# A change to a kernel

A Trainium2 kernel in Tile. Each change is traced through the code before it is run; then its result is given, and at the end why.

## The inputs

From the reference program:

~~~python
D_MODEL = 1024
BATCH = 1
SEQ = 256
DEPTH = 1
ATTN_HEADS = 8
HEAD_DIM = D_MODEL // 16
ATTN_WIDTH = ATTN_HEADS * HEAD_DIM
ROPE_DIM = HEAD_DIM // 4
ROPE_THETA = 500000.0
MOBA_BLOCK = 256
MOBA_TOP_K = 3
QUERY_CHUNK = 64
POOL_WINDOWS = (2, 4, 8, 16)
POOL_GROUPS = len(POOL_WINDOWS)
POOL_WIDTH = D_MODEL // 2
POOL_GROUP_DIM = POOL_WIDTH // POOL_GROUPS
N_BRANCHES = 2
IN_WIDTH = 3 * ATTN_WIDTH + POOL_WIDTH + N_BRANCHES * D_MODEL
D_FF = 2816
CONV_WIDTH = 3
EPS = 1e-6
NEG_INF = -1e30
MIX_WIDTH = D_MODEL
CONV_CH = MIX_WIDTH // 2
RWKV_CH = MIX_WIDTH - CONV_CH
RWKV_HEAD = 64
RWKV_HEADS = RWKV_CH // RWKV_HEAD
CONV_WIDTH_2 = 31
LORA_W = 64
LORA_A = 64
LORA_G = 128
RWKV_PROJ = 3 * RWKV_CH + LORA_W + LORA_A + LORA_G
IN_PROJ = 2 * CONV_CH + RWKV_PROJ
RWKV_SPLITS = [RWKV_CH, 2 * RWKV_CH, 3 * RWKV_CH, 3 * RWKV_CH + LORA_W, 3 * RWKV_CH + LORA_W + LORA_A]
PEER_HEADS = 8
PEER_NKEYS = 128
PEER_EXPERTS = PEER_NKEYS * PEER_NKEYS
PEER_DQ = 256
def setup_inputs(seed=0):
    out = dict(first_inputs(seed))
    for name, value in second_inputs(seed + 1).items():
        if name != "x":
            out[name + "_2"] = value
    return out
def setup_inputs(seed=0):
    import zlib
    import numpy as np
    out = dict(_drawn_inputs(seed))
    spreads = {}
    factors = {'norm_mix_g': 4.576,
     'b_gate': 2.944,
     'q_norm_g': 8.0,
     'k_norm_g': 8.0,
     'norm_ffn_g': 3.805,
     'conv_b': 3.99,
     'ada_b_2': 3.942,
     'norm_mix_g_2': 7.234,
     'conv_dw_b_2': 64.0,
     'conv_ln_w_2': 64.0,
     'conv_ln_b_2': 64.0,
     'rwkv_w2_2': 35.688,
     'rwkv_a0_2': 5.326,
     'rwkv_k_k_2': 41.128,
     'rwkv_k_a_2': 5.36,
     'rwkv_gn_w_2': 64.0,
     'rwkv_gn_b_2': 64.0,
     'norm_ffn_g_2': 64.0,
     'final_g_2': 8.066,
     'conv_dw_w_2': 4.813,
     'rwkv_w0_2': 7.643,
     'peer_w_q_2': 8.0,
     'peer_sub_keys_2': 8.0,
     'peer_u_2': 8.0,
     'peer_v_2': 8.0}
    for name, (base, spread) in spreads.items():
        noise = np.random.default_rng([zlib.crc32(name.encode()), seed]).standard_normal(out[name].shape)
        drawn = base * np.exp(spread * noise) if base else spread * noise
        out[name] = __import__('jax').numpy.asarray(drawn.astype(out[name].dtype))
    for name, factor in factors.items():
        out[name] = (out[name] * factor).astype(out[name].dtype)
    return out
~~~

## The kernel

This version passes the check below. Parts that the changes do not touch are left out, as marked.

~~~python
from contextlib import ExitStack
import numpy as np
import concourse.bass as bass
import concourse.tile as tile
from concourse import mybir
F32 = mybir.dt.float32
F32R = mybir.dt.float32r
BF16 = mybir.dt.bfloat16
F16 = mybir.dt.float16
U32 = mybir.dt.uint32
AF = mybir.ActivationFunctionType
OP = mybir.AluOpType
AX = mybir.AxisListType
PSUM = bass.MemoryType.PSUM
T = 256
D = 1024
KD = 8
EPS = 1e-6
C = 64
NEG = -1e30
UP = 2.0 ** 15
ATT = (3, 1.5, 2, 3)
EARLY = 5
EARLY_2 = 3
EARLY_Q = 3
SPREAD_2 = 1
SPREAD_Q = 0.1
MUL_POOL = False
SUM_POOL = False
LO_POOL = False
TURN = 4.5
GATE_AFTER = 5
RMS_LAG = 2
RMS_LAG_2 = .5
RMS_LAG_Q = 0.6
NORM_2 = "dddddddd"
# ... lines 37 to 43 stand in the diff
MAN_E = ""
COST = (0.8, 1.6, 1, 1.2)
TAPS_PE = ()
TAPS_N = 4
TAPS_WAIT = 0.5
LAST = 1
LATE = 2
ADA_LAG = 2
ADA_PIN = 3
ADA_Q = 'sync'
ADA_1 = 40
WARM_CHAIN = 3
WARM_LEVEL = 0
WARM_GN = 2
WARM_NORM = 0
BG_QKV = 0
LO_QKV = 0
BG_MIXERS = 0
LO_MIXERS = 0.1
BG_GATES = 0.75
LO_GATES = 0
BG_BRANCHES = 0
LO_BRANCHES = 0.25
BG_OUT = 0.5
LO_OUT = 0
BG_FFN = 0.15
LO_FFN = 0
BG_DOWN = 1.05
LO_DOWN = 0
BG_SECOND = 0
LO_SECOND = 0
BG_QUERIES = 1.2
LO_QUERIES = 0.33
BG_EXPERTS = 0.6
LO_EXPERTS = 0
PACE = dict(qkv=(BG_QKV, LO_QKV), mixers=(BG_MIXERS, LO_MIXERS), gates=(BG_GATES, LO_GATES), branches=(BG_BRANCHES, LO_BRANCHES), out=(BG_OUT, LO_OUT), ffn=(BG_FFN, LO_FFN), down=(BG_DOWN, LO_DOWN), second=(BG_SECOND, LO_SECOND), queries=(BG_QUERIES, LO_QUERIES), experts=(BG_EXPERTS, LO_EXPERTS))
RAW, AHEAD = 2, 3
VECS = [
    ("norm_mix_g", 8), ("b_gate", 16), ("pool_scale", 4), ("norm_ffn_g", 8),
    ("conv_w", 132), ("conv_b", 44), ("ada_b_2", 48), ("norm_mix_g_2", 8),
    ("conv_dw_w_2", 124), ("conv_dw_b_2", 4), ("conv_ln_w_2", 4), ("conv_ln_b_2", 4),
    ("rwkv_mu_2", 14), ("rwkv_w0_2", 4), ("rwkv_a0_2", 4), ("rwkv_k_k_2", 4),
    ("rwkv_k_a_2", 4), ("rwkv_r_k_2", 4), ("rwkv_gn_w_2", 4), ("rwkv_gn_b_2", 4),
    ("norm_ffn_g_2", 8),
]
VOFF, _n = {}, 0
for _name, _w in VECS:
    VOFF[_name] = (_n, _w)
    _n += _w
NVEC = _n
def shape_constants():
    p = np.arange(128)
    c = np.arange(64)
    out = []
    def put(name, a):
# ... lines 99 to 134 left out
TWO = 2
# ... lines 136 to 149 left out
class Kern:
    def __init__(self, ctx, tc, a, out, stop=None, dbg=None):
        self.tc, self.nc, self.a, self.out = tc, tc.nc, a, out
        self.stop, self.dbg = stop, dbg or {}
        e = ctx.enter_context
        self.cp = e(tc.tile_pool(name="const", bufs=1))
        self.wp = e(tc.tile_pool(name="weights", bufs=1))
        self.ctx = ctx
# ... lines 158 to 163 left out
        self.turn = {}
# ... lines 165 to 195 left out
    def slot(self, tag, bufs, shape, dt):
        more = self.extra[tag] if self.extra else 0
        n = self.turn.get(tag, 0) % (bufs + more)
        self.turn[tag] = (n + 1) % (bufs + more)
# ... lines 200 to 204 left out
    def prepare(self, depth):
        while len(self.ahead) < depth:
# ... lines 207 to 223 left out
            for i in range(cut):
                at = slice(i * w, i * w + w)
                self.split(hi[:, at], lo[:, at], raw[:, u * 1024 + i * w:u * 1024 + i * w + w], pool)
# ... lines 227 to 236 left out
    def manual(self, scope, engines):
        names = dict(D=mybir.EngineType.DVE, A=mybir.EngineType.Activation, P=mybir.EngineType.Pool, T=mybir.EngineType.PE)
        if engines:
            scope.enter_context(self.tc.manual_schedule(engines={names[e] for e in engines}))
    def rest(self):
        for _, f in self.bg:
            f()
        self.bg = []
    def at(self, delay, f):
        self.n_due += 1
        self.due.append((self.now + delay, self.n_due, f))
# ... lines 248 to 257 left out
    def flow(self, steps, then=None):
        d = next(steps, None)
        if d is not None:
            self.at(d, lambda: self.flow(steps, then))
        elif then:
            then()
    def mm3(self, out, w, x, start, stop):
        mm = self.nc.tensor.matmul
        n = len(w)
        for k in range(n):
            mm(out, w[k][0], x[k][0], start=start and k == 0, stop=False)
            mm(out, w[k][0], x[k][1], start=False, stop=False)
        for k in range(n):
            mm(out, w[k][1], x[k][0], start=False, stop=stop and k == n - 1)
    def linears(self, xs, late=0, bank=None):
        bank = bank or self.mm_bank
        T = xs[0][-1].shape[-1]
        e = len(xs) - late
        if late:
            first = [bank()[:, :T] for _ in range(2)]
# ... lines 278 to 286 left out
    def linear(self, xs, out, first=True, last=True):
        n, k = len(xs), 0
        while k < n:
# ... lines 290 to 292 left out
            at = [slice(b * 128, (b + 1) * 128) for b in range(self.pos, self.pos + m)]
            if self.cur[1] is None:
                for j in range(m):
                    self.nc.tensor.matmul(out, self.cur[0][:, at[j]], xs[k + j][2], start=first and k + j == 0,
                                          stop=last and k + j + 1 == n)
            else:
                w = [tuple(h[:, b] for h in self.cur) for b in at]
# ... lines 300 to 303 left out
    def mm_bank(self, tag="mm"):
        bufs = 2 if self.second else 4
        return self.ps.tile([128, 512], F32, tag=tag, name=tag, bufs=bufs)
    def small(self):
        return self.mm_bank("sm")
    def rms_begin(self):
        self.rms_ps = self.small()[:, 0:2]
    def rms_add(self, x, k, delay=1, pool=False, only=False):
# ... lines 312 to 316 left out
        ps = self.rms_ps
# ... lines 318 to 320 left out
                                      start=(k == 0 or only) and tt == 0, stop=k == KD - 1, skip_group_check=True)
        self.at(delay, f)
    def rms_end(self, r=None):
        if r is None:
            r = self.act.tile([128, 2], F32, tag="rstd", name="rstd", bufs=2)
        self.rsqrt(r, self.rms_ps, 0)
        return r
    def warm(self, p, n):
        for i in range(n):
            self.nc.tensor.matmul(p[:, 0:T], self.zero, self.zero[:, 0:1].to_broadcast([128, 256]), start=True, stop=True)
    def spread(self, r, warm=0):
        p = self.small()[:, :T]
        self.warm(p, warm)
        for tt in range(2):
            self.nc.tensor.matmul(p[:, tt * 128:tt * 128 + 128], r[:, tt:tt + 1].to_broadcast([128, 128]),
                                  self.c("ident"), start=True, stop=True)
        return p
    def rsqrt(self, out, src, e):
        self.nc.scalar.activation(out, src, AF.Sqrt, bias=self.eps[:src.shape[0], e:e + 1])
        self.nc.vector.reciprocal(out, out)
    def save(self, name, t):
        if name in self.dbg:
            self.nc.sync.dma_start(self.dbg[name], t)
    def run(self):
        tc, nc, cp = self.tc, self.nc, self.cp
        self.keep = cp.tile([128, 256], F32, name="keep")
        self.eps = cp.tile([128, 4], F32, name="eps")
        self.u3 = [cp.tile([128, KD, T + 2], F32R, name=n) for n in ("u3hi", "u3lo")]
        self.qe = cp.tile([128, EARLY_Q, T], F32, name="qe")
        self.mod = cp.tile([128, 48], F32, name="mod")
        self.xd = tc.dram_tile([128, 2, D], F32, name="xd")
        self.mean = cp.tile([128, 1], F32, name="mean")
        nc.vector.memset(self.mean, 1.0 / D)
        self.zero = cp.tile([128, 128], BF16, name="zero")
        nc.vector.memset(self.zero, 0.0)
        for i, v in enumerate((EPS, 1e-24, 1e-5, 64e-5)):
            nc.vector.memset(self.eps[:, i:i + 1], v)
        with ExitStack() as s:
            cp2 = s.enter_context(tc.tile_pool(name="const2", bufs=1))
            self.cst = cp2.tile([128, NCONST - 256], F32, name="cst")
            self.vec = cp2.tile([128, NVEC], F32, name="vec")
            self.x = cp2.tile([128, KD, T], F32, name="x")
            self.gs = cp2.tile([128, 2, KD], F32, name="gs")
            self.sums = cp2.tile([128, 2], F32, name="sums")
            self.rstd2 = cp2.tile([128, 2], F32, name="rstd2")
            with ExitStack() as s1:
                self.ps = s1.enter_context(tc.tile_pool(name="ps1", bufs=1, space=PSUM))
                more = s1.enter_context(tc.tile_pool(name="weights2", bufs=1))
                self.extra = {"pool": more, "raw": 2, "whi": 2, "wlo": 2}
                self.act = s1.enter_context(tc.tile_pool(name="act1", bufs=1))
                self.manual(s1, MAN_1)
                self.block1()
            self.save("x1", self.x)
            self.save("mod", self.mod)
# ... lines 375 to 381 stand in the diff
                self.save("x2", self.x)
                if self.stop == 2:
                    return
        with ExitStack() as s:
            self.peer(s)
    def ada_begin(self):
        nc = self.nc
        cb = self.act.tile([128, D], F32, name="cb")
        nc.gpsimd.tensor_copy(cb[:, 0:1], self.pin)
        nc.scalar.dma_start(cb, bass.AP(tensor=self.a["c_2"].tensor, offset=self.a["c_2"].offset,
                                        ap=[[0, 128], [1, D]]))
        nc.scalar.activation(cb, cb, AF.Silu)
        mraw = self.act.tile([128, 48], F32, name="mraw")
        ws = {}
        def step(m):
            def f():
                if m < ADA_1:
                    w = ws[m] = self.act.tile([128, D], F32, tag="ada", name="ada", bufs=ADA_LAG + 1)
                    if m < ADA_PIN:
                        nc.gpsimd.tensor_copy(w[:, 0:1], self.pin)
                    getattr(nc, ADA_Q).dma_start(w, self.a["ada_w_2"][m])
                n = m - ADA_LAG
                if n >= 0:
                    junk = self.act.tile([128, D], F32, tag="junk", name="junk", bufs=1)
                    last = nc.vector.scalar_tensor_tensor(junk, ws.pop(n), 1.0, cb, op0=OP.mult, op1=OP.mult,
                                                          accum_out=mraw[:, n:n + 1])
                if n in (15, ADA_1 - 1):
                    at = slice(0, 16) if n == 15 else slice(16, ADA_1)
                    nc.vector.tensor_add(self.mod[:, at], mraw[:, at], self.v("ada_b_2")[:, at])
                if n == 15:
                    self.gain(0)
                    with self.tc.issue_after(last.ins):
                        nc.vector.tensor_copy(self.mod[:, ADA_1:], self.v("ada_b_2")[:, ADA_1:])
            return f
        self.bg = [(1, step(m)) for m in range(ADA_1 + ADA_LAG)]
    def ada_rest(self, free, sums):
        nc, n = self.nc, 48 - ADA_1
        cb, junk = free[:, 0:D], free[:, D:2 * D]
        room = [free[:, i:i + D] for i in range(2 * D, free.shape[1] - D + 1, D)]
        nc.scalar.dma_start(cb, bass.AP(tensor=self.a["c_2"].tensor, offset=self.a["c_2"].offset,
                                        ap=[[0, 128], [1, D]]))
        nc.scalar.activation(cb, cb, AF.Silu)
        def step(m):
            if m < n:
                nc.sync.dma_start(room[m % len(room)], self.a["ada_w_2"][ADA_1 + m])
            if m >= 2:
                nc.vector.scalar_tensor_tensor(junk, room[(m - 2) % len(room)], 1.0, cb, op0=OP.mult, op1=OP.mult,
                                               accum_out=sums[:, m - 2:m - 1])
            if m == n + 1:
                at = self.mod[:, ADA_1:]
                nc.vector.tensor_add(at, at, sums)
        return [(1, lambda m=m: step(m)) for m in range(n + 2)]
    def gain(self, i):
        mod = self.mod.rearrange("p (a b) -> p a b", a=6)
# ... lines 436 to 452 left out
    def block1(self):
# ... lines 454 to 475 left out
        with ExitStack() as sm:
            self.mix = sm.enter_context(tc.tile_pool(name="mix", bufs=1))
            with ExitStack() as sa:
                self.att = sa.enter_context(tc.tile_pool(name="att", bufs=1))
                self.attention(gq)
                self.mixers(hx)
            self.branches(sm.enter_context(tc.tile_pool(name="branch", bufs=1)))
        with ExitStack() as sf:
            self.ffn(sf.enter_context(tc.tile_pool(name="ffn", bufs=1)))
    def attention(self, gq):
# ... lines 486 to 490 left out
        for g in range(3):
            ps = [self.mm_bank() for _ in range(2)]
# ... lines 493 to 510 left out
            for tt in range(2):
# ... lines 512 to 536 left out
                def turn(g=g, tt=tt, qn=qn):
                    pt = self.mm_bank("sm")
# ... lines 539 to 542 left out
                self.at(TURN + tt, turn)
# ... lines 544 to 554 left out
        def scores(h):
            pr, hp = divmod(h, 2)
            sl = slice(hp * 64, hp * 64 + 64)
            pS = self.mm_bank("sm")
            nc.tensor.matmul(pS[:, 0:128], qT[sl, pr, 0:128], kT[sl, pr, 0:128], start=True, stop=True)
            nc.tensor.matmul(pS[:, 128:384], qT[sl, pr, 128:256], kT[sl, pr, 0:256], start=True, stop=True)
            S = act.tile([128, 384], F32, tag="S", name="S", bufs=3)
            nc.vector.scalar_tensor_tensor(S, pS[:, 0:384], 0.125, cm, op0=OP.mult, op1=OP.add)
            mx = act.tile([128, 4], F32, tag="mx", name="mx", bufs=4)
            for tt, (a, b) in enumerate(parts):
                nc.vector.tensor_reduce(mx[:, tt:tt + 1], S[:, a:b], axis=AX.X, op=OP.max, negate=True)
                nc.scalar.activation(S[:, a:b], S[:, a:b], AF.Exp, bias=mx[:, tt:tt + 1],
                                     accum_out=mx[:, 2 + tt:3 + tt])
            nc.vector.reciprocal(mx[:, 2:4], mx[:, 2:4])
            for tt, (a, b) in enumerate(parts):
                nc.vector.tensor_scalar(S[:, a:b], S[:, a:b], mx[:, 2 + tt:3 + tt], None, op0=OP.mult)
            keep[h] = S
            if h == GATE_AFTER:
                self.gate_b = act.tile([128, 384], F32, tag="S", name="S", bufs=3)[:, 0:16]
                nc.gpsimd.tensor_copy(self.gate_b, self.v("b_gate"))
        def turned(h):
            pP = self.mm_bank("sm")
# ... lines 577 to 581 left out
        def values(pr):
            po = self.mm_bank("sm")[:, :T]
# ... lines 584 to 590 left out
        for h in range(8):
            first = ATT[0] + ATT[1] * h
            self.at(first, lambda h=h: scores(h))
            self.at(first + ATT[2], lambda h=h: turned(h))
            if h % 2:
                self.at(first + ATT[3], lambda h=h: values(h // 2))
    def mixers(self, hx):
# ... lines 598 to 606 left out
        for g in range(4):
# ... lines 608 to 615 left out
                nx = act.tile([128, 16 + T], F32, tag="ps", name="pacc", bufs=4)
# ... lines 617 to 625 left out
            def f(g=g, cur=cur):
                pm = self.mm_bank("sm")[:, :T]
# ... lines 628 to 632 left out
            self.at(3, f)
# ... lines 634 to 667 left out
        for m, ps in zip(range(KD), self.linears(mx, LATE)):
# ... lines 669 to 672 left out
    def ffn(self, act):
# ... lines 674 to 702 left out
        for ft in range(22):
            ps = self.mm_bank().rearrange("p (a t) -> p a t", a=2)
            for i in range(2):
# ... lines 706 to 709 left out
                elif ft == 1 and i == 0:
                    nc.scalar.copy(rb, self.spread(rs))
                    after(0, first)
                    for k in range(KD):
                        self.at(.5 + k * .5, lambda k=k: norm(k))
# ... lines 715 to 719 left out
        for m, ps in zip(range(KD), self.linears(vx, LATE)):
# ... lines 721 to 759 left out
    def norms(self, i, src, dst, lag, n):
        nc = self.nc
        rb = self.act.tile([128, T], F32, tag="nrb", name="nrb", bufs=1)
        def ready():
# ... lines 764 to 770 left out
            self.at(lag[1], normalise)
        def normalise():
            nc.scalar.copy(rb, self.spread(self.rstd2, WARM_NORM))
            at = rb, self.gs[:, i], self.mod[:, 24 * i:24 * i + 8]
            if i:
                self.modulated(*at, *(d[:, :, :T] for d in dst), NORM_Q)
            else:
                self.modulated_whole(*at, dst, NORM_2)
        self.lo_rate = LO_NORM_Q if i else LO_NORM_2
        self.at(lag[0], ready)
        xs = [(src[0][:, k], src[1][:, k]) for k in range(KD)]
        turn = iter(range(n))
        bank = lambda: self.two_banks()[:, 0] if next(turn) < 2 else self.mm_bank()
        for m, ps in zip(range(n), self.linears(xs, LATE, bank)):
            yield m, ps, rb
    def two_banks(self, warm=0):
        p = self.ps.tile([128, 2, 512], F32, tag="two", name="two", bufs=TWO)
# ... lines 788 to 796 left out
    def block2(self, rstd):
# ... lines 798 to 840 left out
        for (kind, m), ps in zip(PROJ, projections()):
# ... lines 842 to 845 left out
            if kind == "a":
                self.shifted = nc.vector.tensor_tensor(self.cy[:, m, 30:], ps, cb.pop(m), op=OP.mult)
                taps = self.taps_act if m in TAPS_ACT else self.taps_pe if m in TAPS_PE else self.taps_dve
                self.at(.5, lambda m=m, taps=taps: self.flow(taps(m), self.taps_done))
# ... lines 850 to 855 left out
            if m == 13:
                self.at(.5, lambda: self.flow(self.low_rank()))
            elif kind == "k":
                self.at(.5, lambda m=m - 4: self.key_norm(m))
            elif kind == "r":
                self.at(.5, lambda m=m: self.flow(self.heads(m), self.chunks_ready))
            elif kind == "v":
                self.at(.5, lambda m=m - 8: self.flow(self.values2(m), self.chunks_ready))
        for half in range(2):
# ... lines 865 to 870 left out
            for m in range(KD):
# ... lines 872 to 876 left out
                if half:
                    self.rms_add(x[:, m], m, RMS_LAG_Q if m == KD - 1 else 1)
                    self.scaled(m, gs[:, 1, m:m + 1], n3)
                    if m % 4 == 3:
                        self.at(1, lambda m=m: self.by_tokens(m // 4))
        for m, ps, rb in self.norms(1, n3, self.u3, (RMS_LAG_Q, SPREAD_Q), EARLY_Q):
            self.early(ps, rb, self.qe[:, m])
        self.tick(0, True)
    def by_tokens(self, g):
        nc = self.nc
        xt = self.kr.rearrange("p a b c -> p (a b c)").rearrange("p (t d) -> p t d", t=2)
        for tt in range(2):
            pt = self.mm_bank("sm")
# ... lines 890 to 895 left out
    def low_rank(self):
# ... lines 897 to 914 left out
        for m in range(0, 4, 2):
            p = self.mm_bank("sm")
# ... lines 917 to 924 left out
    def key_norm(self, m):
# ... lines 926 to 928 left out
        if m == 3:
            self.at(.5, self.key_sums)
    def key_sums(self):
# ... lines 932 to 944 left out
        self.at(.5, lambda: self.flow(self.key_scale(rb)))
    def key_scale(self, rb):
        nc = self.nc
        for m in range(0, 4, 2):
            p = self.mm_bank("sm").rearrange("p (a t) -> p a t", a=2)
# ... lines 950 to 961 left out
    def heads(self, m):
        nc, act = self.nc, self.act
        mm = nc.tensor.matmul
        half = [slice(0, 64), slice(64, 128)]
        four = lambda t: t.rearrange("p (c t) -> p c t", c=4)
        two = lambda t: t.rearrange("p (b s) -> p b s", b=2)
# ... lines 968 to 978 left out
        p = self.mm_bank("sm").rearrange("p (c k s) -> p c k s", c=4, k=2)
        pb = self.mm_bank("sm")[:, :T]
        for c in range(4):
            mm(p[:, c], beb[:, c], kr[:, :, c * C:c * C + C], start=True, stop=True)
# ... lines 983 to 989 left out
        mm(pb, self.c("ones64"), bonus, start=True, stop=True)
# ... lines 991 to 1001 left out
        for lv in range(1, 6):
            p = self.two_banks(WARM_LEVEL)
            self.quads(lambda c, h, b, i: mm(p[h, b, i * C:i * C + C], A[h, c], cut(W, c, h), start=True, stop=True))
            X = act.tile([128, T], F32, tag="X", name="X", bufs=4)
            nc.scalar.copy(two(X), self.by4(p))
# ... lines 1007 to 1009 left out
            self.quads(lambda c, h, b, i: mm(p[h, b, i * C:i * C + C], cut(X, c, h), cut(Wt, c, h), start=True, stop=True))
            nc.vector.tensor_tensor(two(Wt), two(Wt), self.by4(p), op=OP.subtract)
# ... lines 1012 to 1017 left out
    def values2(self, m):
        nc, act = self.nc, self.act
        mm = nc.tensor.matmul
        half = [slice(0, 64), slice(64, 128)]
        four = lambda t: t.rearrange("p (c t) -> p c t", c=4)
        two = lambda t: t.rearrange("p (b s) -> p b s", b=2)
# ... lines 1024 to 1030 left out
        nc.scalar.copy(two(kp), self.by4(p))
# ... lines 1032 to 1034 left out
        p = self.mm_bank("sm")
        for c in range(4):
            mm(p[:, c * 128:c * 128 + 128], etb[:, c], kr[:, :, c * C:c * C + C], start=True, stop=True)
# ... lines 1038 to 1044 left out
        nc.scalar.copy(two(te), self.by4(pt))
# ... lines 1046 to 1048 left out
        def f(c, h, b, i):
            for n, l in enumerate((QE[h, c, 0:C], QE[h, c, C:], te[h, c * C:c * C + C])):
                mm(p[h, b, n * 128 + i * C:n * 128 + i * C + C], l, tv[h, c], start=True, stop=True)
        self.quads(f)
        for n, dst in enumerate((self.sg, self.eN, self.av)):
            nc.scalar.copy(two(dst[:, m]), p[:, :, n * 128:n * 128 + 128])
# ... lines 1055 to 1058 left out
    def chunks(self):
        nc, act = self.nc, self.act
        mm = nc.tensor.matmul
        cut = lambda t, c: t[:, :, c * C:c * C + C]
        two = lambda t: t.rearrange("p (b m) s -> p b m s", b=2)
        S0 = None
        for c in range(4):
            def products(*pairs):
                p = self.two_banks(WARM_CHAIN)
                def f(m, h, b, i):
                    for n, (l, r) in enumerate(pairs):
                        mm(p[h, b, i * C:i * C + C], l(m, h), r(m, h), start=n == 0, stop=n == len(pairs) - 1)
# ... lines 1071 to 1078 left out
            if c:
                p = products((query(0), of(S0)))
                G = act.tile([128, 4, C], F32, tag="G", name="G", bufs=1)
                nc.vector.tensor_tensor(two(G), p, two(cut(self.sg, c)), op=OP.add)
# ... lines 1083 to 1092 left out
            if c < 3:
                p = products((lambda m, h, c=c: self.tb[h, m, c], of(U)))
                S1 = act.tile([128, 4, C], F32, tag="S", name="S", bufs=2)
                nc.vector.tensor_tensor(two(S1), p, two(N), op=OP.add)
                nc.vector.tensor_tensor(S1, S1, self.ends[:, :, c, None].to_broadcast([128, 4, C]), op=OP.mult)
            def y(c=c, U=U, S0=S0, products=products, query=query):
                p = products((lambda m, h: self.QB[h, m, c], of(U)), *([(query(1), of(S0))] if c else []))
                Y = act.tile([128, 4, C], F32, tag="Y", name="Y", bufs=2)
                nc.vector.tensor_tensor(two(Y), p, two(cut(self.eN, c)), op=OP.add)
                self.flow(self.group_norm(c, Y))
            self.at(.25 if c < 3 else 0, y)
            S0 = S1
            yield .5
    def group_norm(self, c, Y):
# ... lines 1107 to 1110 left out
        sm = act.tile([128, 2, 4], F32, tag="ysm", name="ysm", bufs=2)
        bc = lambda t: t[:, :, None].to_broadcast([128, 4, C])
        nc.vector.tensor_reduce(sm[:, 0], Y, axis=AX.X, op=OP.add)
        nc.vector.tensor_scalar(sm[:, 0], sm[:, 0], 1.0 / C, None, op0=OP.mult)
        nc.vector.tensor_tensor(Y, Y, bc(sm[:, 0]), op=OP.subtract)
        nc.scalar.activation(q, Y, AF.Square, scale=0.125)
        yield .25
        nc.vector.tensor_reduce(sm[:, 1], q, axis=AX.X, op=OP.add)
        self.rsqrt(sm[:, 1], sm[:, 1], 3)
        nc.vector.tensor_tensor(Y, Y, bc(sm[:, 1]), op=OP.mult)
# ... lines 1121 to 1144 left out
        self.tap0(m)
        for j in range(30):
            t = self.act.tile([128, T], F32, tag="ct", name="ct", bufs=4)
            nc.scalar.activation(t, self.cy[:, m, j:j + T], AF.Copy, scale=self.v("conv_dw_w_2", j * 4 + m))
            nc.gpsimd.tensor_tensor(self.cacc[:, m], self.cacc[:, m], t, op=OP.add)
            if j % TAPS_TICK == 0:
                yield .5
    def taps_pe(self, m):
        nc = self.nc
        w = self.v("conv_dw_w_2").rearrange("p (j m) -> p j m", m=4)
        for g in range(0, 31, TAPS_N):
            n = min(TAPS_N, 31 - g)
            dg = self.act.tile([128, TAPS_N, 128], F32, tag="dg", name="dg", bufs=2)
            nc.gpsimd.tensor_tensor(dg[:, :n], self.c("ident")[:, None, :].to_broadcast([128, n, 128]),
                                    w[:, g:g + n, m, None].to_broadcast([128, n, 128]), op=OP.mult)
            yield TAPS_WAIT
            p = self.mm_bank("sm")[:, :T]
            for j in range(n):
                nc.tensor.matmul(p, dg[:, j], self.cy[:, m, g + j:g + j + T], start=j == 0, stop=j == n - 1)
            acc = self.cacc[:, m]
            if g == 0:
                nc.scalar.activation(acc, p, AF.Identity, bias=self.v("conv_dw_b_2", m))
            else:
                nc.vector.tensor_tensor(acc, acc, p, op=OP.add)
    def taps_done(self):
        self.taps -= 1
        if self.taps == 0:
            self.taps = 1
            self.flow(self.conv_norm())
    def conv_norm(self):
        nc, act, acc = self.nc, self.act, self.cacc
        yhi, ylo = self.u3
        pm = self.small()[:, :T]
        for m in range(4):
            nc.tensor.matmul(pm, self.c("mean"), acc[:, m], start=m == 0, stop=m == 3)
        sq = self.cy[:, :, 0:T]
        for m in range(4):
            nc.vector.scalar_tensor_tensor(acc[:, m], pm, -2.0, acc[:, m], op0=OP.mult, op1=OP.add)
            nc.scalar.activation(sq[:, m], acc[:, m], AF.Square)
        yield 1
        pv = self.small()[:, :T]
        for m in range(4):
            nc.tensor.matmul(pv, self.c("mean"), sq[:, m], start=m == 0, stop=m == 3)
        rs = act.tile([128, T], F32, name="cvr")
        nc.scalar.activation(rs, pv, AF.Sqrt, scale=2.0, bias=self.eps[:, 2:3])
        nc.vector.reciprocal(rs, rs)
        for m in range(4):
            nc.vector.tensor_mul(acc[:, m], acc[:, m], rs)
            nc.scalar.activation(acc[:, m], acc[:, m], AF.Silu, scale=self.v("conv_ln_w_2", m),
                                 bias=self.v("conv_ln_b_2", m))
            self.split(yhi[:, m, :T], ylo[:, m, :T], acc[:, m])
            yield .25
        self.taps = 0
        self.save("yc", acc)
    def peer(self, s):
# ... lines 1200 to 1213 stand in the diff
        io = pp.tile([128, 128], F16, name="io")
        nc.scalar.copy(io, self.c("iota"))
        HJ = 64
        H = [None, None]
        H[0] = e(tc.tile_pool(name="h0", bufs=1)).tile([128, HJ, T], F32, name="H0")
        gp = e(tc.tile_pool(name="gp", bufs=1))
        mm = nc.tensor.matmul
        def up(half):
            for i in range(HJ // 2):
                p = uni()
                for u in range(2):
                    self.linear(ux, p[:, u * T:(u + 1) * T])
                nc.scalar.activation(H[half][:, 2 * i:2 * i + 2], p.rearrange("p (a t) -> p a t", a=2), AF.Gelu)
        ss = pp.tile([128, 2, 3], F32, name="fss")
        def products(a, w, v, start, stop):
            tt, dh = divmod(a, 2)
            mm(acc[a], w[:, tt * 128:tt * 128 + 128], v[:, dh * 512:dh * 512 + 512], start=start, stop=stop)
        def down(half):
            tail = []
            for i in range(HJ // 2):
                if half and i == HJ // 2 - 4:
                    nc.scalar.activation(ss[:, 0, 0:1], H[1][:, 2 * i, 0:1], AF.Square)
                    nc.scalar.activation(ss[:, 0, 0:1], ss[:, 0, 0:1], AF.Sqrt)
                if half == i == 0:
                    wh, wl = (gp.tile([128, 8, 64, 2], F16, tag="A", name="A", bufs=2).rearrange("p a b c -> p (a b c)")
                              .bitcast(F32R).rearrange("p (a t) -> p a t", a=2) for _ in range(2))
                else:
                    wh, wl = ((self.u3[n].rearrange("p (a b) t -> p a b t", b=2))[:, i % 4, :, :T] for n in range(2))
                src = H[half][:, 2 * i:2 * i + 2]
                nc.scalar.copy(wh, src)
                nc.vector.tensor_tensor(wl, src, wh.bitcast(F32), op=OP.subtract)
                for u in range(2):
                    hi, lo = self.unit()
                    first = half + i + u == 0
                    todo = [(w[:, u], v) for w, v in ((wh, hi), (wl, hi), (wh, lo))]
                    if half and i >= HJ // 2 - LAST:
                        tail.append(todo)
                        continue
                    for n, (w, v) in enumerate(todo):
                        for a in range(4):
                            products(a, w, v, first and n == 0, False)
            for a in range(4):
                for j, todo in enumerate(tail):
                    for n, (w, v) in enumerate(todo):
                        products(a, w, v, False, j == len(tail) - 1 and n == 2)
        def spread(half, g):
            t8 = slice(g * 8, g * 8 + 8)
            A = gp.tile([128, 8, 64, 2], F16, tag="A", name="A", bufs=2)
            B = gp.tile([128, 8, HJ // 2, 2], F16, tag="B", name="B", bufs=1)
            G = gp.tile([128, 2, 8, HJ // 2, 2], F16, tag="G", name="G", bufs=2)
            pairs = lambda t: t.rearrange("p (a b) -> p a b", b=2)[:, None]
            of = lambda t, n: t[:, t8, None].to_broadcast([128, 8, n // 2, 2])
            nc.vector.tensor_tensor(B, pairs(io[:, half * HJ:half * HJ + HJ]).to_broadcast([128, 8, HJ // 2, 2]),
                                    of(jr, HJ), op=OP.is_equal)
            for n in range(2):
                nc.vector.tensor_tensor(G[:, n], B, of(gb[:, n], HJ), op=OP.mult)
            nc.vector.tensor_tensor(A, pairs(io).to_broadcast([128, 8, 64, 2]), of(ir, 128), op=OP.is_equal)
            return A.rearrange("p t a b -> p t (a b)"), G.rearrange("p n t a b -> p n t (a b)")
        def gated(half, g, A, G):
            p = grp().rearrange("p (t j) -> p t j", t=8)
            for t in range(8):
                for n in range(2):
                    mm(p[:, t], A[:, t], G[:, n, t], start=n == 0, stop=n == 1)
            h = H[half][:, :, g * 8:g * 8 + 8]
            nc.vector.tensor_tensor(h, p.rearrange("p t j -> p j t"), h, op=OP.mult)
        def steps(half):
            held = []
            def f(g):
                if held:
                    gated(half, g - 1, *held.pop())
                if g < T // 8:
                    held.append(spread(half, g))
            return [(1, lambda g=g: f(g)) for g in range(T // 8 + 1)]
        with ExitStack() as sk:
            self.manual(sk, MAN_Q)
            tk = sk.enter_context(tc.tile_pool(name="topk", bufs=1))
            sk = tk.tile([128, 16, 128], F32, name="sk")
            nc.scalar.dma_start(sk, self.a["sub_keys"])
            sc = tk.tile([128, 2, 16, 128], F32, name="sc")
            top = [self.top_experts(tk, sc, grp, ir, jr, gb, tt) for tt in range(2)]
            def scores(m, q):
                pc = grp()[:, :T].rearrange("p (a b) -> p a b", a=2)
                for tt in range(2):
                    mm(pc[:, tt], q[:, tt * 128:tt * 128 + 128], sk[:, m], start=True, stop=True)
                nc.scalar.copy(sc[:, :, m], pc)
            self.bg, self.bg_sum = [(START_Q, lambda: None)], 0.0
# ... lines 1300 to 1315 stand in the diff
            self.rest()
            self.tick(0, True)
            self.pace("experts")
        self.manual(s, MAN_E)
        H[1] = e(tc.tile_pool(name="h1", bufs=1)).tile([128, HJ, T], F32, name="H1")
        self.bg = steps(0)
        up(1)
        self.rest()
        self.bg = steps(1)
        down(0)
        self.rest()
        self.save("H0", H[0])
        old = H[0].rearrange("p j t -> p (j t)")
        xt, y = (old[:, n * 2048:(n + 1) * 2048].rearrange("p (a d) -> p a d", a=2) for n in range(2))
        gt, fg = old[:, 4096:5120], old[:, 5120:6144]
        junk = old[:, 6144:8192].rearrange("p (a d) -> p a d", a=2)
        def gates():
            nc.scalar.dma_start(xt, self.xd)
            nc.scalar.dma_start(fg, bass.AP(tensor=self.a["final_g_2"].tensor, offset=self.a["final_g_2"].offset,
                                            ap=[[0, 128], [1, D]]))
            for g in range(2):
                p = grp()
                for i in range(4):
                    m = 40 + 4 * g + i
                    nc.tensor.transpose(p[:, i * 128:(i + 1) * 128], self.mod[:, m:m + 1].to_broadcast([128, 128]),
                                        self.c("ident"))
                nc.scalar.activation(gt[:, g * 512:(g + 1) * 512], p, AF.Copy, scale=1.0 / UP)
        sums = pp.tile([128, 48 - ADA_1], F32, name="asum")
        self.bg = [*self.ada_rest(old[:, 8192:], sums), (1, gates)]
        down(1)
        self.rest()
        if self.stop == 3:
            self.save("H1", H[1])
        cut = [slice(dh * 512, dh * 512 + 512) for dh in range(2)]
        for tt in range(2):
            r = ss[:, tt, 2:3]
            for dh, ds in enumerate(cut):
                nc.vector.tensor_tensor(y[:, tt, ds], acc[2 * tt + dh], gt[:, ds], op=OP.mult)
                nc.vector.tensor_tensor(xt[:, tt, ds], xt[:, tt, ds], y[:, tt, ds], op=OP.add)
                nc.scalar.activation(junk[:, tt, ds], xt[:, tt, ds], AF.Square, scale=1.0 / 32,
                                     accum_out=ss[:, tt, dh:dh + 1])
                if dh == 0:
                    nc.vector.tensor_add(r, ss[:, tt, 0:1], self.eps[:, 0:1])
            nc.scalar.activation(r, ss[:, tt, 1:2], AF.Sqrt, bias=r)
        for tt in range(2):
            r = ss[:, tt, 2:3]
            nc.vector.reciprocal(r, r)
            for ds in cut:
                nc.vector.scalar_tensor_tensor(y[:, tt, ds], xt[:, tt, ds], r, fg[:, ds], op0=OP.mult, op1=OP.mult)
                nc.sync.dma_start(self.out[tt * 128:(tt + 1) * 128, ds], y[:, tt, ds])
    def top_experts(self, tk, sc, grp, ir, jr, gb, tt):
        nc = self.nc
        v = nc.vector
        LOW = -3.0e38
        io16 = self.c("iota")[:, 0:16]
        def top16(val, idx, src, scratch):
            v.max(val[:, 0:8], src)
            v.max_index(idx[:, 0:8], val[:, 0:8], src)
            v.match_replace(scratch, val[:, 0:8], src, LOW)
            v.max(val[:, 8:16], scratch)
            v.max_index(idx[:, 8:16], val[:, 8:16], scratch)
        tv = tk.tile([128, 8, 2, 16], F32, tag="tv%d" % tt, name="tv", bufs=1)
        ti = tk.tile([128, 8, 2, 16], U32, tag="ti%d" % tt, name="ti", bufs=1)
        tf = tk.tile([128, 8, 2, 16], F32, tag="tf%d" % tt, name="tf", bufs=1)
        bv = tk.tile([128, 8, 16], F32, tag="bv%d" % tt, name="bv", bufs=1)
        bi = tk.tile([128, 8, 16], U32, tag="bi%d" % tt, name="bi", bufs=1)
        cand = []
        def scores(m):
            scr = tk.tile([128, 128], F32, tag="scr", name="scr", bufs=2)
            top16(tv[:, m // 2, m % 2], ti[:, m // 2, m % 2], sc[:, tt, m], scr)
        def pairs(h):
            scr = tk.tile([128, 256], F32, tag="scr2", name="scr2", bufs=2)
            top16(bv[:, h], bi[:, h], cand[0][:, h], scr)
        for m in range(16):
            yield COST[0], lambda m=m: scores(m)
        def sums(h):
            if h == 0:
                cand.append(tk.tile([128, 8, 256], F32, tag="cand", name="cand", bufs=2))
                v.tensor_copy(tf, ti)
            nc.gpsimd.tensor_tensor(cand[0][:, h].rearrange("p (a b) -> p a b", a=16),
                                    tv[:, h, 0][:, :, None].to_broadcast([128, 16, 16]),
                                    tv[:, h, 1][:, None, :].to_broadcast([128, 16, 16]), op=OP.add)
        def best(h):
            if h < 8:
                sums(h)
            if h:
                pairs(h - 1)
        for h in range(9):
            yield COST[1] if h else .3, lambda h=h: best(h)
        def softmax():
            g = tk.tile([128, 8, 16], F32, tag="gate", name="gate", bufs=1)
            z = tk.tile([128, 8], F32, tag="z", name="z", bufs=1)
            v.tensor_tensor(g, bv, bv[:, :, 0:1].to_broadcast([128, 8, 16]), op=OP.subtract)
            nc.scalar.activation(g, g, AF.Exp)
            v.tensor_reduce(z, g, axis=AX.X, op=OP.add)
            v.reciprocal(z, z)
            v.tensor_tensor(g, g, z[:, :, None].to_broadcast([128, 8, 16]), op=OP.mult)
            def by_slot():
                p = grp()
                ts = slice(tt * 128, tt * 128 + 128)
                nc.tensor.transpose(p[:, 0:128], g, self.c("ident"))
# ... lines 1417 to 1423 stand in the diff
            nf = tk.tile([128, 8, 16], F32, tag="nf", name="nf", bufs=2)
            out = tk.tile([128, 8, 16], F32, tag="nfo", name="nfo", bufs=2)
            if p2 == 0:
                v.tensor_scalar(n, bi, 4, None, op0=OP.logical_shift_right)
            else:
                v.tensor_scalar(n, bi, 15, None, op0=OP.bitwise_and)
            v.tensor_copy(nf, n)
            def part(g):
                hs = slice(2 * g, 2 * g + 2)
                q = tk.tile([128, 2, 16, 16], F32, tag="pick", name="q", bufs=2)
                v.tensor_tensor(q.rearrange("p h k a -> p (h k) a"),
                                nf[:, hs].rearrange("p h k -> p (h k)")[:, :, None].to_broadcast([128, 32, 16]),
                                io16[:, None, :].to_broadcast([128, 32, 16]), op=OP.is_equal)
                nc.gpsimd.tensor_tensor(q, q, tf[:, hs, p2][:, :, None, :].to_broadcast([128, 2, 16, 16]), op=OP.mult)
                return lambda: v.tensor_reduce(out[:, hs], q, axis=AX.X, op=OP.add)
            rest = []
            for g in range(5):
                yield
                if rest:
                    rest.pop()()
                if g < 4:
                    rest.append(part(g))
            def by_slot():
# ... lines 1447 to 1453 stand in the diff
                yield COST[3], lambda it=it: next(it, None)
def host_inputs(i):
    g = {k: np.asarray(v) for k, v in i.items()}
    one = {k: v[0] for k, v in g.items() if v.ndim > 1 and v.shape[0] == 1}
    a = {}
    a["x"] = one["x"].T.reshape(KD, 128, T).transpose(1, 0, 2)
    w_in = one["w_in"]
    a["w_qkv"] = w_in[:, :1536].reshape(2, 4, 128, 3, 512).transpose(3, 0, 2, 1, 4).reshape(6, 128, 2048)
    wa = one["w_branch_attn"].reshape(4, 128, 8, 128).transpose(2, 0, 1, 3)
    wb = one["w_branch_pool"].reshape(4, 128, 8, 128).transpose(2, 0, 1, 3)
    wab = np.concatenate([wa, wb], 1).reshape(-1, 16, 128, 128).transpose(0, 2, 1, 3)
    up = one["w_up"].reshape(KD, 128, 2, 22, 128).transpose(3, 2, 0, 1, 4).reshape(-1, 16, 128, 128)
    a["w_fm"] = np.concatenate([
        blocks(w_in[:, 1536:]), wab, blocks(one["w_out"], LATE), up.transpose(0, 2, 1, 3),
        blocks(one["w_down"], LATE),
    ], 0).reshape(-1, 128, 2048)
    a["w_pool"] = one["w_pool"].transpose(1, 0, 2)
    a["q_norm_g"], a["k_norm_g"] = one["q_norm_g"], one["k_norm_g"]
    a["c_2"] = one["c_2"]
    a["ada_w_2"] = one["ada_w_2"].T.reshape(48, 128, D)
    w2 = one["w_in_2"].reshape(KD, 128, 22, 128)
    order = [{"a": 0, "b": 4}.get(kind, 8) + m for kind, m in PROJ]
    w2 = np.concatenate([w2[:, :, m:m + 1] for m in order], 2).reshape(D, 2816)
    wo = one["w_out_2"]
    a["w2_fm"] = np.concatenate([blocks(w2, LATE), blocks(wo[:512]), blocks(wo[512:]), blocks(one["peer_w_q_2"], LATE)],
                                0).reshape(-1, 128, 2048)
    a["lora"] = np.stack([np.concatenate([one["rwkv_w2_2"], one["rwkv_a2_2"]], 0), one["rwkv_g2_2"]], 1)
    a["sub_keys"] = one["peer_sub_keys_2"].transpose(3, 0, 1, 2).reshape(128, 16, 128)
    u = one["peer_u_2"].reshape(128, 64, 2, KD, 128)
    a["peer_u_2"] = u.transpose(1, 4, 2, 3, 0).reshape(64, 128, 2048)
    a["peer_v_2"] = one["peer_v_2"].reshape(128, 64, 2048).transpose(1, 0, 2)
    a["final_g_2"] = g["final_g_2"]
    a["vecs"] = np.concatenate([vec_cols(one[n]) for n, _ in VECS], 1)
    a["consts"] = np.concatenate([c for _, c in CONSTS], 1)
    return {k: np.ascontiguousarray(v) for k, v in a.items()}
def build(nc, arrays):
    aps = {n: nc.dram_tensor("in_" + n, v.shape, mybir.dt.from_np(v.dtype), kind="ExternalInput").ap()
           for n, v in arrays.items()}
    out = nc.dram_tensor("out", (T, D), F32, kind="ExternalOutput").ap()
    with tile.TileContext(nc) as tc, ExitStack() as ctx:
        Kern(ctx, tc, aps, out).run()
def kernel(**inputs):
    import concourse.bacc as bacc
    from concourse.bass_utils import run_bass_kernel_spmd
    arrays = host_inputs(inputs)
    nc = bacc.Bacc("TRN2", target_bir_lowering=False, num_devices=1)
    build(nc, arrays)
    r = run_bass_kernel_spmd(nc, [{"in_" + n: v for n, v in arrays.items()}], core_ids=[0])
    return r.results[0]["out"].reshape(1, T, D)
~~~

## The check

Each version is built for the chip and then run in the instruction-level simulator with its race detector on. The run must end, and the outputs must be finite and agree with the reference within bounds. A version can fail by a data race, a semaphore race, a deadlock, NaN or inf, wrong values, a read of memory that it has not written, or a refusal by the build. The simulator fills memory that was never written with NaN and refuses most reads of bytes that still belong to an earlier tile. Tile gives a tile its slot at its first write; tiles of one tag take their slots in the order in which the code first writes them, while other ready work may be reordered; a deadlock over slots is found when the kernel is built.

## Change 1, to the kernel above

~~~diff
--- before.py
+++ after.py
@@ -37,7 +37,8 @@
 NORM_Q = 'dddddddd'
 LO_NORM_2 = 0
 LO_NORM_Q = 0
-START_Q = 3
+START_Q = 6
+SCORES_Q = 4
 MAN_1 = ""
 MAN_2 = ""
 MAN_Q = 'DP'
@@ -375,7 +376,7 @@
             if self.stop == 1:
                 return
             with ExitStack() as s2:
-                self.ps = s2.enter_context(tc.tile_pool(name="ps2", bufs=1, space=PSUM))
+                self.ps = self.ctx.enter_context(tc.tile_pool(name="ps2", bufs=1, space=PSUM))
                 self.act = s2.enter_context(tc.tile_pool(name="act2", bufs=1))
                 self.manual(s2, MAN_2)
                 self.block2(self.rstd2)
@@ -1200,14 +1201,15 @@
         tc, nc = self.tc, self.nc
         self.pace("queries")
         e = s.enter_context
-        ps = e(tc.tile_pool(name="ps3", bufs=1, space=PSUM))
         pp = e(tc.tile_pool(name="peer", bufs=1))
         more = e(tc.tile_pool(name="weights3", bufs=1))
         self.extra = {"pool": more, "raw": 1, "whi": 0, "wlo": 0}
         ux = [(self.u3[0][:, k, :T], self.u3[1][:, k, :T]) for k in range(KD)]
-        uni = lambda n=512: ps.tile([128, 512], F32, tag="u", name="psu", bufs=2)[:, :n]
-        grp = lambda: ps.tile([128, 512], F32, tag="g", name="psg", bufs=2)
-        acc = [ps.tile([128, 512], F32, name=f"acc{i}") for i in range(4)]
+        ps = self.ps
+        uni = lambda n=512: ps.tile([128, 512], F32, tag="mm", name="psu", bufs=2)[:, :n]
+        grp = lambda: ps.tile([128, 512], F32, tag="sm", name="psg", bufs=2)
+        acc = [a[:, i] for a in [ps.tile([128, 2, 512], F32, tag="two", name="acc", bufs=TWO) for _ in range(2)]
+               for i in range(2)]
         ir = pp.tile([128, T, 2], F16, name="ir")
         room = self.qe.rearrange("p a t -> p (a t)").bitcast(F16).rearrange("p (a t b) -> p a t b", a=3, b=2)
         gb, jr = room[:, 0:2], room[:, 2]
@@ -1300,16 +1302,16 @@
             def queries():
                 for m in range(EARLY_Q):
                     yield self.qe[:, m]
-                turn = iter((3, 1, 0, 2))
+                turn = iter((None, 0, 1, 2))
                 def bank():
                     n = next(turn, None)
                     return uni(T) if n is None else acc[n][:, :T]
                 for pq in self.linears(ux, 0, bank):
-                    q = tk.tile([128, T], F32, tag="q", name="q", bufs=5)
+                    q = tk.tile([128, T], F32, tag="q", name="q", bufs=6)
                     nc.scalar.copy(q, pq)
                     yield q
             for m, q in zip(range(16), queries()):
-                self.at(max(2, EARLY_Q - m), lambda m=m, q=q: scores(m, q))
+                self.at(max(SCORES_Q, EARLY_Q + SCORES_Q - 2 - m), lambda m=m, q=q: scores(m, q))
                 self.bg += [next(top[tt]) for tt in range(2)]
             self.bg += [*top[0], *top[1]]
             up(0)
@@ -1417,7 +1419,7 @@
                 two = p[:, 0:128, None].to_broadcast([128, 128, 2])
                 nc.scalar.activation(gb[:, 0, ts], two, AF.Copy, scale=UP)
                 v.scalar_tensor_tensor(gb[:, 1, ts], two, UP, gb[:, 0, ts], op0=OP.mult, op1=OP.subtract)
-            self.at(2, by_slot)
+            self.at(5, by_slot)
         yield COST[2], softmax
         def index(p2, dst):
             n = tk.tile([128, 8, 16], U32, tag="n", name="n", bufs=1)
@@ -1447,7 +1449,7 @@
                 p = grp()
                 nc.tensor.transpose(p[:, 0:128], out, self.c("ident"))
                 nc.scalar.copy(dst[:, tt * 128:(tt + 1) * 128], p[:, 0:128, None].to_broadcast([128, 128, 2]))
-            self.at(2, by_slot)
+            self.at(5, by_slot)
         for p2, dst in ((0, ir), (1, jr)):
             it = index(p2, dst)
             for _ in range(6):
~~~

### Trace

1. Hunks in order.
- Constants: `START_Q` goes 3 to 6, and `SCORES_Q = 4` is new.
- `ps2` moves from `s2` to `self.ctx`, so its PSUM banks outlive block 2.
- `peer` drops pool `ps3`. `uni` takes tag `mm`, `grp` takes `sm`, and `acc` becomes two `[128, 2, 512]` tiles of tag `two`.
- The query banks `turn` become None, 0, 1, 2. Tag `q` goes to 6 buffers, and `scores` is delayed further.
- `by_slot` in `softmax` and in `index` goes from delay 2 to 5.

2. PSUM space. In block 2, `mm_bank` gives `bufs = 2 if self.second else 4`, and `two_banks` allocates `[128, 2, 512]` with `bufs=TWO`, TWO = 2. A `[128, 512]` F32 tile is 2048 bytes, one bank. With the second-block count, the pool takes 2 (`mm`) + 2 (`sm`) + 2×2 (`two`) = 8 banks. The new tiles use the same three tags, shapes and counts, so the total stays at 8. The Trainium skill's PSUM page gives 8 banks of 2 KiB. `ps1` closes with `s1` before `ps2` opens, so the two never coexist.

3. Lifetime. Can `peer` use the pool after `s2` closes? `self.ctx = ctx` is the stack opened in `build` after `tc`, so it closes after `run()` returns and before the TileContext. `self.ps` is last assigned to `ps2`, hence `ps = self.ps` names an open pool. SBUF pools `act2` and `const2` close while this PSUM pool is open. They lie in a different memory, and `act2` was opened after `ps2`. No printed line ties SBUF release to PSUM release.

4. Indexing of `acc`. The comprehension yields tile 0 half 0, tile 0 half 1, tile 1 half 0, tile 1 half 1. Each `a[:, i]` is `[128, 512]`, one whole bank. `products` writes `acc[a]` with `dh*512:dh*512+512` columns of v, 512 wide. The output fits one bank, and `start` on `acc[0]` clears bits only in its own bank. Four open groups sit in four banks, so none clears another's partial sums.

5. Slots of tag `two`. Do the held `acc` tiles block another tile? They need both `two` slots until the last reads. The printed users of `two_banks` are `heads`, `chunks` and `norms`, all in block 2. The last are `norms(1, ...)`, whose first two outputs use it; these are traced before `self.tick(0, True)` ends `block2`. `peer` asks for no further `two` tile. First writes come in order: `acc` tile 0 at query 4, tile 1 at query 6. Both wait only on reads already traced. No cycle.

6. Query banks by hand. Queries 0, 1, 2 come from `self.qe`. Query 3 gets None, hence `uni(T)`. Queries 4, 5, 6 get `acc[0]`, `acc[1]`, `acc[2]`; from 7 to 15 the exhausted iterator gives None and `uni` again. Each is followed at once by `nc.scalar.copy(q, pq)`. The later `products` write with start, ordered after that read by the tile's dependencies. `acc[3]` is untouched until `products` starts it with `first and n == 0`. Nothing is read before a write.

7. Are there enough `q` slots? `scores` for m ≥ 1 is due at now + 4; m = 0 is due at max(4, 3+4-2) = 5. The tick lines are left out. The pace constants agree with about one unit per `linear`: 33 background units at rate 0.6 need 55, and `up` holds 64 linears. So `q` of query 3 is read about when query 7 is produced, and query 9 is the first to reuse its slot. At most about five are pending; six are provided.

8. Can `top16` read `sc[:, tt, m]` before `scores(m, q)` copies it? This is the dangerous order: the read would be traced before the write. The first background item costs 6, then each score item 0.8, two per m, at `BG_QUERIES = 1.2`. If an item runs once its cost is accumulated, m = 0 reads at about 6.8/1.2 = 5.67, after 5. For m = 3 it reads at (6.8+4.8)/1.2 = 9.67, and its write is due about 1+4 = 5. For m = 15, 25.7 against about 17. Before the change m = 0 had 3.8/1.2 = 3.17 against 3. The start moves by 2.5 units and the write by 2, so the margin widens from 0.17 to 0.67. The order of work inside one tick is left out, but the shift favours the write.

9. Later `by_slot`: does a closure outlive its tile? `gate` has one buffer. `[*top[0], *top[1]]` places the second softmax after the whole of `top[0]`'s index work (14.4 cost) and `top[1]`'s `best` (12.3): over 20 units against a delay of 5. `nfo` has two buffers. The third `out` comes only after the second index (7.2) and the next `best` (12.3) and softmax (1): about 17 units after the first `out` was finished. Both readers run first.

10. What if `up(0)` ends early? Total background cost is 6 + 2×(12.8+12.3+1+14.4) = 87, or 72.5 units, against 13 + 64 = 77 linears. Work that slips to `self.rest()` would be at the tail of `top[1]`, whose two `out` tiles have two slots. The remaining `by_slot` calls run in `self.tick(0, True)`, inside the `topk` scope and before `steps(0)` is built, so `ir`, `jr` and `gb` are written before `spread` reads them.

11. Overlay of `gb` and `jr` on `qe`. Delays of 5 and 4 for queries 0 to 2 put their reads long before `softmax`, so no query is overwritten.

12. Space in SBUF: `q` adds 1024 bytes. The `topk` tiles sum to 65568, `gp` 9216, `H0` 65536, `peer` about 1350, `const` about 21080: 162750 bytes. The weight slots are in omitted lines. If `RAW`, `AHEAD` are their counts with 4096-byte hi/lo tiles, they add 3×8192 + 6×4096 = 49152, giving 211902 against about 208 KiB usable (the Trainium skill's SBUF page). It fits narrowly on that assumption; the exact total cannot be formed.

13. Slots of `sm` and `mm` in `peer`. `scores`, `by_slot`, `gated` and `gates` each write a bank and evacuate it in the same call; none holds two. GpSimd touches none of them, and PE, ScalarE and VectorE accesses go through tile dependencies. No bank conflict or cycle opens.

14. Weighing: no fault follows from the printed lines. The riskiest access is `top16` reading `sc[:, tt, m]`, closed by `START_Q = 6` against `max(SCORES_Q, EARLY_Q + SCORES_Q - 2 - m)`. Remaining doubt is the narrow SBUF total and the omitted tick lines. The forecast is a pass.

Verdict before the run: it passes the check (chance of passing: 84 in 100).

### Result

The version passed the check. It also gave the right result on a Trainium2 chip.

## Why change 1 passed

A near version read memory that it had not written, or went out of bounds:

~~~text
RuntimeError: Attempt to read data for sbuf tensor sc_6916 (id: 775) accessed memory that's potentially conflicting with
  - lora_4547 (line 826, 
~~~

From that version to this one:

~~~diff
--- before.py
+++ after.py
@@ -38,5 +38,5 @@
 LO_NORM_2 = 0
 LO_NORM_Q = 0
-START_Q = 5
+START_Q = 6
 SCORES_Q = 4
 MAN_1 = ""
~~~

The tightest place is the first top-16 search against the first write of its input. `top16` reads `sc[:, tt, m]`, and `nc.scalar.copy(sc[:, :, m], pc)` writes it inside a deferred `scores`. Tile orders a read only behind writes already traced, so the write must be traced first.

For m = 0 the change makes that delay max(4, 3 + 4 - 2) = 5. The search waits behind a placeholder costing `START_Q`, plus `COST[0]` = 0.8, at `BG_QUERIES` = 1.2. With `START_Q = 6` it comes at 6.8/1.2 = 5.67, after 5.

The near version differs only in `START_Q = 5`: 5.8/1.2 = 4.83, before 5. Its message fits. A read of `sc_6916` met bytes conflicting with `lora_4547`, an earlier tile, so part of `sc` had not yet been written over them. The read is likely that of m = 0, since the message names no index. The old constants gave 3.8/1.2 = 3.17 against 3.

The deciding rule, that the write be traced before the read, rests on the code and the message. The tick lines are left out, so the pacing arithmetic is a model, which the two outcomes support.

The trace in hindsight. The forecast was right, and step 8 decided it: 5.67 against 5. The same model puts the near version's read too early.

Step 9 is false in "`best` (12.3)": `COST[1]` is 1.6, so the nine items cost 0.3 + 8 × 1.6 = 13.1. Its conclusion stands, the gap only widening.

Step 10 is false in "= 87, or 72.5 units": with 13.1 the total is 6 + 2 × 41.3 = 88.6, or 73.8, still below 77.

Steps 7, 8 and 10 rest on left-out tick lines, step 12 on assumed weight slots. The pass settles that the build found room in SBUF and no slot deadlock, and the chip run gave the right result.

To carry over. When a change delays a deferred producer and moves a paced consumer's start, compute both trace times for the first item under the pacing constants, because Tile cannot order a read behind a write not yet traced.
